# A change to a kernel

A Trainium2 kernel in raw Bass. Each change is traced through the code before it is run; then its result is given, and at the end why.

## The inputs

From the reference program:

~~~python
D_MODEL = 1024
BATCH = 1
SEQ = 256
DEPTH = 2
N_A = DEPTH // 2
N_B = DEPTH - N_A
N_META = 16
POOL_WINDOWS = (2, 4, 8, 16)
N_POOL_GROUPS = len(POOL_WINDOWS)
POOL_GROUP_DIM = D_MODEL // N_POOL_GROUPS
MAX_WINDOW = max(POOL_WINDOWS)
N_HEADS = 8
QK_NOPE_DIM = 128
QK_ROPE_DIM = 64
V_HEAD_DIM = 128
Q_LORA_RANK = 384
KV_LORA_RANK = 256
ROPE_THETA = 10000.0
ATTN_SCALE = (QK_NOPE_DIM + QK_ROPE_DIM) ** -0.5
Q_BLOCK = 128
N_EXPERT_GROUPS = 4
EXPERTS_PER_GROUP = 8
N_EXPERTS = N_EXPERT_GROUPS * EXPERTS_PER_GROUP
TOP_K_IN_GROUP = 2
D_EXPERT = 256
MOE_GROUP_ROWS = 256
RMS_EPS = 1e-6
NEG_INF = -1e30
D_FF = 2816
NORM_EPS = 1e-6
NSA_HEADS = 8
NSA_KV_HEADS = 2
NSA_GROUP = NSA_HEADS // NSA_KV_HEADS
NSA_HEAD_DIM = 64
CMP_BLOCK = 32
CMP_STRIDE = 16
SEL_BLOCK = 64
SEL_TOPK = 16
WINDOW = 512
FORCE_SCORE = 1e4
SSD_HEADS = 16
SSD_HEAD_DIM = 64
SSD_D_INNER = SSD_HEADS * SSD_HEAD_DIM
SSD_GROUPS = 2
SSD_STATE = 128
SSD_CONV = 4
SSD_CHUNK = 128
SSD_NORM_EPS = 1e-5
def setup_inputs(seed=0):
    out = dict(first_inputs(seed))
    for name, value in second_inputs(seed + 1).items():
        if name != "x":
            out[name + "_2"] = value
    return out
def setup_inputs(seed=0):
    import zlib
    import numpy as np
    out = dict(_drawn_inputs(seed))
    spreads = {}
    factors = {'b_q_norm': 3.362,
     'router_g_bias': 3.202,
     'a_cmp_pe_k_2': 191.128,
     'a_cmp_pe_v_2': 8.0,
     'c_w1_2': 8.0,
     'c_w2_2': 8.0,
     'c_ln_b_2': 5.739,
     'c_k_k_2': 7.438}
    for name, (base, spread) in spreads.items():
        noise = np.random.default_rng([zlib.crc32(name.encode()), seed]).standard_normal(out[name].shape)
        drawn = base * np.exp(spread * noise) if base else spread * noise
        out[name] = __import__('jax').numpy.asarray(drawn.astype(out[name].dtype))
    for name, factor in factors.items():
        out[name] = (out[name] * factor).astype(out[name].dtype)
    return out
~~~

## The kernel

This version passes the check below. Parts that the changes do not touch are left out, as marked.

~~~python
import math
from contextlib import ExitStack
import numpy as np
import concourse.bass as bass
from concourse import mybir
F32 = mybir.dt.float32
F32R = mybir.dt.float32r
ALU = mybir.AluOpType
ACT = mybir.ActivationFunctionType
AX = mybir.AxisListType.X
P = 128
D = 1024
KT = D // P
SEQ = 256
# ... lines 15 to 23 left out
ROPE = 64
V_DIM = 128
# ... lines 26 to 28 left out
N_GROUPS = 4
PER_GROUP = 8
# ... lines 31 to 33 left out
CAP = 32
# ... lines 35 to 38 left out
HD = 64
# ... lines 40 to 51 left out
RC = 32
# ... lines 53 to 58 left out
C_ID, C_ONE, C_CAUSAL, C_TRI, C_ROT, C_HEAD = 0, 128, 256, 384, 512, 640
# ... lines 60 to 62 left out
C_IOTA = C_RWK + 2 * RC
C_HSEL = C_IOTA + 8
# ... lines 65 to 70 left out
def constants():
# ... lines 72 to 83 left out
    inv = (np.float32(10000.0) ** (-np.arange(0, ROPE, 2, dtype=np.float32) / np.float32(ROPE))).astype(np.float32)
# ... lines 85 to 109 left out
SLOTS = 10
UNIT = 2048
# ... lines 112 to 259 left out
    def at(self, n):
        return self.sem, self.base + n
    def one(self):
        self.given += 1
        return self.sem, 1
# ... lines 265 to 269 left out
class Stream:
    def __init__(self, nc, ins):
        self.nc = nc
        with nc.sbuf_tensor("w_rounded", [P, SLOTS, UNIT], F32R) as self.rounded:
# ... lines 274 to 276 left out
        self.units, at = [], {}
# ... lines 278 to 291 left out
        self.slot, self.before, self.turn = [], [], []
# ... lines 293 to 324 left out
        more = ctx.enter_context(self.nc.sbuf_tensor(label, [P, n, UNIT], F32, side="right"))
# ... lines 326 to 344 left out
class Core:
    def __init__(self, nc, ins):
# ... lines 347 to 351 left out
        with nc.sbuf_tensor("rs", [P, 2, L1], F32) as self.rs:
            pass
        self.spread = nc.alloc_sbuf_tensor("spread", [P, 2, L1], F32R)
# ... lines 355 to 357 left out
        self.ps = nc.alloc_psum_tensor("ps", [P, 8, 512], F32)
# ... lines 359 to 363 left out
    def sig(self, name):
        if name not in self.signals:
            self.signals[name] = self.spare.pop() if self.spare else Signal(self.nc, name)
        return self.signals[name].begin()
    def retire(self, *names):
        for name in names:
            self.spare.append(self.signals.pop(name))
# ... lines 371 to 375 left out
    def con(self, at, n=P):
        return self.cst[:, at:at + n]
    def col(self, name, i=0, n=1):
        at = VEC_AT[name] + i
# ... lines 380 to 386 left out
        self.name, self.x, self.store, self.T, self.token_tiles, self.by, self.after, self.onto = name, x, store, T, tiles, by, after, onto
# ... lines 388 to 396 left out
        self.K, self.group = K, group
        self.loads = [(g, b) for g in group for b in range(len(g.loads))]
    def run(self, before, banks=8):
        K, nc, S = self.K, self.K.nc, self.K.stream
# ... lines 401 to 403 left out
        tiles = []
# ... lines 405 to 466 left out
def pool_mixer(K):
    nc, I, S = K.nc, K.ins, K.stream
    gt = KT // POOL_G
    band_unit, w_unit = S.take("pool_band"), S.take("pool_w")
    with ExitStack() as ctx:
# ... lines 472 to 484 left out
        eps_set, squared_a, squared_v, rooted, inverse = (K.sig(n) for n in ("eps_set", "squared", "squared_v", "rooted", "inverse"))
# ... lines 486 to 532 left out
        def _(act):
# ... lines 534 to 540 left out
            nc.scalar.activation(st[:, 1], st[:, 0], ACT.Sqrt, bias=eps, scale=1.0 / D).then_inc(*rooted.one())
# ... lines 542 to 553 left out
        def _(dve):
# ... lines 555 to 562 left out
            dve.wait_ge(*rooted.at(1))
            nc.vector.reciprocal(st[:, 2], st[:, 1]).then_inc(*inverse.one())
# ... lines 565 to 595 left out
REST = 32 + N_META
def moe(K, layer, gain):
    nc, S = K.nc, K.stream
    with ExitStack() as ctx:
# ... lines 600 to 603 left out
        with nc.sbuf_tensor(f"x_all_{layer}", [P, KT + 1, L1], F32) as x_all:
# ... lines 605 to 615 left out
        S.borrowed = [(flat(K.sq), routing["squares_read"]), (flat(K.xn), xn_free.at(1))]
# ... lines 617 to 663 left out
        S.extra, S.borrowed = [], []
def route(K, layer, room, gain, small, gate, pos, count, x, counted, placed, priced, x_taken, xl_made):
# ... lines 666 to 674 left out
    scaled, squared, summed, rooted = K.sig("scaled"), K.sig("squared"), K.sig("summed"), K.sig("rooted")
# ... lines 676 to 680 left out
    sums, lgT = K.rs[:, 0], K.rs[:, 1]
# ... lines 682 to 720 left out
    def scalar(act):
# ... lines 722 to 734 left out
        nc.scalar.activation(small[0:N_META, 2, 20:21], K.ps[0:N_META, 7, AT + 2:AT + 3], ACT.Sqrt, bias=K.eps[0:N_META, eps:eps + 1],
                             scale=1.0 / D).then_inc(*rooted.one())
# ... lines 737 to 748 left out
    def vector(dve, choose_first, copy_first, copy_second, copy_last):
        def do(ins):
            link(dve, K.dve_step, ins)
        v = nc.vector
        S = lambda a, b: small[:, :, a:b]
        groups = lambda ap: ap.rearrange("p t (g e) -> p t g e", g=N_GROUPS)
        of_group = S(12, 16).rearrange("p t (g e) -> p t g e", e=1).to_broadcast([P, 3, N_GROUPS, PER_GROUP])
# ... lines 756 to 763 left out
        dve.wait_ge(*rooted.at(1))
        v.reciprocal(S(21, 22), S(20, 21)).then_inc(*inverse.one())
# ... lines 766 to 775 left out
        v.tensor_tensor(S(0, 4), G, S(8, 9).to_broadcast([P, 3, 4]), ALU.subtract).then_inc(*ex.one())
# ... lines 777 to 783 left out
        do(v.scalar_tensor_tensor(out=S(24, 32), in0=S(40, 48), scalar=NEG, in1=S(24, 32), op0=ALU.mult, op1=ALU.add))
# ... lines 785 to 789 left out
        v.tensor_tensor(groups(mask), in_group(24), of_group, ALU.mult).then_inc(*chosen.one())
# ... lines 791 to 820 left out
        v.tensor_tensor(groups(gate[:]), in_group(32), of_group, ALU.mult).then_inc(*priced.one())
# ... lines 822 to 824 left out
def experts_in_slots(K, layer, ctx, xs, gate, pos, x, placed, x_taken, xl_made, xn_free, gu, dn, gu_done, dn_done):
    nc, S = K.nc, K.stream
# ... lines 827 to 830 left out
    sel, selr = sb("sel", [P, 2, 2, P], F32R), sb("sel_rest", [REST, 2, P], F32R)
# ... lines 832 to 843 left out
    def tensor(pe, first=False):
# ... lines 845 to 880 left out
        def gate_up(i, ks, ahead=False):
            for k in ks:
                pe.wait_ge(*S.arrived(gu[KT * i + k]))
                w = S.buf(gu[KT * i + k])
                for j in range(4):
                    R = slice(j * CAP, (j + 1) * CAP)
# ... lines 887 to 897 left out
        def down(i, halves=(0, 1), ks=range(ET)):
            pe.wait_ge(hidT_made.sem, i + 1)
            for half in halves:
                if i:
                    pe.wait_ge(y_split.sem, 2 * i - 1 + half)
                for k in ks:
                    u = dn[4 * i + 2 * half + k]
                    pe.wait_ge(*S.arrived(u))
                    for j in range(4):
                        R = slice(j * CAP, (j + 1) * CAP)
# ... lines 908 to 1085 left out
    nc, S = K.nc, K.stream
# ... lines 1087 to 1089 left out
    tiles = [flat(buf)[:, n * L1:(n + 1) * L1] for buf in room for n in range(flat(buf).shape[1] // L1)]
# ... lines 1091 to 1205 left out
    nc, S = K.nc, K.stream
# ... lines 1207 to 1262 left out
        last = K.nc.tensor.matmul(out, low[:, w], oh[:, i], start=False, stop=k == HEADS - 1)
    return last
def mla_heads(K, oT, passing, first_parts):
    nc, S = K.nc, K.stream
# ... lines 1267 to 1272 left out
    tiles = [(0, what, i) for what, i in MLA_TILES] + [(p, what, i) for p in (1, 2, 3) for what, i in MLA_TILES_LATER]
    with ExitStack() as ctx:
# ... lines 1275 to 1286 left out
        rs = K.rs[:, 1]
# ... lines 1288 to 1297 left out
        hk_made, hq_made, sq_made, summed, rooted = K.sig("hk_made"), K.sig("hq_made"), K.sig("squared"), K.sig("summed"), K.sig("rooted")
# ... lines 1299 to 1323 left out
        def _(pe):
# ... lines 1325 to 1364 left out
            def turn_tail(i):
                pe.wait_ge(*tail_copied.at(i + 1))
                nc.tensor.transpose(K.ps[:, 4 + tails[i] % 2, V_DIM:2 * V_DIM], lsq[:, i, 0:V_DIM], K.con(C_ID)).then_inc(*tail_turned.one())
# ... lines 1368 to 1393 left out
            for u in range(n + 2):
                if u < n and not (units[u][0] == "head" and units[u][1] % 2):
# ... lines 1396 to 1401 left out
                    if kind == "head":
                        for t, lo, hi in parts:
                            for j in range(2):
                                nc.tensor.matmul(K.ps[:, (u + j) % 2, lo:hi], qn[:, i + j, t * P:(t + 1) * P], kn[:, i + j, 0:hi - lo], start=True, stop=False)
                            for j in range(2):
                                R = slice(j * ROPE, (j + 1) * ROPE)
# ... lines 1408 to 1410 left out
                    else:
                        for j in range(4):
                            nc.tensor.matmul(K.ps[32 * j:32 * j + 32, u % 2, 0:L1], qn[:, 4 * i + j, L1 - 32:], kn[:, 4 * i + j], start=True, stop=False,
                                             tile_position=(0, 32 * j))
                        for j in range(4):
                            R = slice(j % 2 * ROPE, (j % 2 + 1) * ROPE)
                            mm = nc.tensor.matmul(K.ps[32 * j:32 * j + 32, u % 2, 0:L1], qr[R, 2 * i + j // 2, L1 - 32:], kr[R], start=False, stop=True,
                                                  tile_position=(j % 2 * ROPE, 32 * j))
# ... lines 1419 to 1437 left out
                if 1 <= u <= n:
# ... lines 1439 to 1445 left out
                    for at in (64 * i, 64 * i + 32) if kind == "tail" else ():
                        mm = nc.tensor.matmul(K.ps[at:at + N_META, 2 + w % 2, 2 * P:W], Pr[:, w % 3, 2 * P:L1], K.con(C_ID), start=True, stop=True,
                                              tile_position=(0, at))
# ... lines 1449 to 1454 left out
                if u >= 2:
# ... lines 1456 to 1466 left out
                    else:
                        for kt in range(3):
                            for j in range(4):
                                h, at = 4 * i + j, kt * P + 32 * j
                                row = h // 2 * 32 if kt == 2 else 0
                                R, col = slice(row, row + Q_TILES_1[kt][1]), (h % 2 if kt == 2 else h) * V_DIM
# ... lines 1473 to 1481 left out
        def _(act):
            def root(summed, bank, scale, to, made):
                act.wait_ge(*summed.at(1))
                nc.scalar.activation(to, K.ps[:, bank, 0:L1], ACT.Sqrt, bias=K.eps[:, 0:1], scale=scale).then_inc(*made.one())
# ... lines 1486 to 1544 left out
        def _(dve):
# ... lines 1546 to 1582 left out
            dve.wait_ge(*rooted.at(1))
# ... lines 1584 to 1658 left out
class PostNorm:
    def __init__(self, K, gain, factor, rows_at=4):
        self.K, self.gain, self.grow, self.rows_at = K, gain, factor ** -2, rows_at
        K.posts += 1
        sig = lambda name: K.sig(f"post_{name}_{K.posts % 2}")
# ... lines 1664 to 1674 left out
        nc, K = self.K.nc, self.K
# ... lines 1676 to 1682 left out
        nc, K = self.K.nc, self.K
# ... lines 1684 to 1691 left out
    def vector(self, dve):
        nc, K = self.K.nc, self.K
        for t in range(2):
            dve.wait_ge(*self.squared.at(t + 1))
            nc.vector.reciprocal(self.ss[:, 2, t:t + 1], self.ss[:, 1, t:t + 1]).then_inc(*self.inverse.one())
# ... lines 1697 to 1699 left out
        nc, K = self.K.nc, self.K
# ... lines 1701 to 1705 left out
        self.K, self.post, self.free_at, self.eps = K, post, post.rows_at, 1e-6
# ... lines 1707 to 1728 left out
class AfterExperts:
    def __init__(self, K):
        self.K, self.free_at, self.eps = K, 0, 1e-12
        self.squared, self.added, self.summed = K.sig("norm_squared"), K.sig("norm_squared_v"), K.sig("norm_summed")
        self.rooted, self.inverse = K.sig("norm_rooted"), K.sig("norm_inverse")
# ... lines 1734 to 1747 left out
        K, nc = self.K, self.K.nc
# ... lines 1749 to 1751 left out
    def late_scalar(self, act, n, bank):
        K, nc = self.K, self.K.nc
        if 4 <= n < 4 + KT:
            nc.scalar.activation(self.sq[:, n - 4, 0:SEQ], self.src(n - 4), ACT.Square).then_inc(*self.squared.one())
        if n == len(FF_ORDER):
            act.wait_ge(*self.summed.at(1))
            nc.scalar.activation(K.rs[:, 0, 0:SEQ], bank, ACT.Sqrt, bias=K.eps[:, 0:1], scale=1.0 / D).then_inc(*self.rooted.one())
    def late_vector(self, dve, n):
        K, nc = self.K, self.K.nc
# ... lines 1761 to 1764 left out
        if n == len(FF_ORDER):
            dve.wait_ge(*self.rooted.at(1))
# ... lines 1767 to 1770 left out
    def settled(self, pe):
        pe.wait_ge(*self.rooted.at(1))
# ... lines 1773 to 1775 left out
class NormAfterPost:
    def __init__(self, K, post, gain, X):
        self.K, self.post, self.gain, self.X = K, post, gain, X
        self.squared, self.summed, self.rooted = K.sig("norm_squared"), K.sig("norm_summed"), K.sig("norm_rooted")
# ... lines 1780 to 1783 left out
        K, nc = self.K, self.K.nc
# ... lines 1785 to 1789 left out
    def scalar(self, act, between=None):
        K, nc = self.K, self.K.nc
# ... lines 1792 to 1797 left out
        nc.scalar.activation(K.rs[:, 0, 0:SEQ], self.total(), ACT.Sqrt, bias=K.eps[:, 0:1], scale=1.0 / D).then_inc(*self.rooted.one())
    def root(self, dve, between=None):
        K, nc = self.K, self.K.nc
# ... lines 1801 to 1805 left out
        dve.wait_ge(*self.rooted.at(1))
        link(dve, self.inverse, nc.vector.reciprocal(K.rs[:, 1, 0:SEQ], K.rs[:, 0, 0:SEQ]))
    def make(self, dve, k):
        K, nc = self.K, self.K.nc
# ... lines 1810 to 1815 left out
def ffn(K, name, g_in, g_out, entry):
    nc, S = K.nc, K.stream
# ... lines 1818 to 1821 left out
    with ExitStack() as ctx:
# ... lines 1823 to 1831 left out
        rs = K.rs[:, 1, 0:SEQ]
        x_high, x_split, squared, summed = K.sig("x_high"), K.sig("x_split"), K.sig("squared"), K.sig("squares_added")
        totalled, rooted = K.sig("summed"), K.sig("rooted")
# ... lines 1835 to 1842 left out
        last = len(FF_ORDER) - 1
# ... lines 1844 to 1853 left out
        def _(pe):
# ... lines 1855 to 1902 left out
            for n, (what, i) in enumerate(FF_ORDER[0:last]):
# ... lines 1904 to 1910 left out
                if i == 0:
                    pe.wait_ge(*rooted.at(1))
# ... lines 1913 to 1929 left out
        def _(act):
# ... lines 1931 to 1962 left out
            nc.scalar.activation(K.rs[:, 0, 0:SEQ], total, ACT.Sqrt, bias=K.eps[:, root_eps:root_eps + 1], scale=1.0 / D).then_inc(*rooted.one())
# ... lines 1964 to 1978 left out
        def _(dve):
# ... lines 1980 to 1990 left out
            def scale(b):
                dve.wait_ge(*added.at(b + 1))
                nc.vector.tensor_tensor(z[:, b % 2], z[:, b % 2], K.rs[:, 1:2, 0:SEQ].to_broadcast([P, 2, SEQ]), ALU.mult).then_inc(*scaled.one())
# ... lines 1994 to 2017 left out
            dve.wait_ge(*rooted.at(1))
# ... lines 2019 to 2039 left out
def nsa_ssd(K, post, gain, post_gain):
    nc = K.nc
    X = K.xn[:, :, 0:SEQ]
    with ExitStack() as outer:
        joined = outer.enter_context(nc.sbuf_tensor("joined", [P, 2, 512 + SSD_INNER], F32))
        with ExitStack() as ctx:
# ... lines 2046 to 2050 left out
            with ExitStack() as inner:
# ... lines 2052 to 2054 left out
                def lies_under(name, shape):
                    with nc.sbuf_tensor(name, shape, F32R) as under:
# ... lines 2057 to 2072 left out
def project_tokens(K, post, gain, X, qkv, tv):
    nc, S = K.nc, K.stream
# ... lines 2075 to 2077 left out
    bank = lambda n: banks[n % 7]
    total, by_token = K.ps[:, turned, 0:SEQ], K.ps[:, turned, SEQ:SEQ + 2]
    with ExitStack() as ctx:
# ... lines 2081 to 2084 left out
        inv = sb("ab_inv", [P, 2, 2], F32)
# ... lines 2086 to 2094 left out
        squared, added, summed, rooted, inverse = (K.sig(s) for s in ("norm_squared", "squares_added", "norm_summed", "norm_rooted", "norm_inverse"))
# ... lines 2096 to 2171 left out
        def _(act):
# ... lines 2173 to 2198 left out
            nc.scalar.activation(K.rs[:, 0, 0:SEQ], total, ACT.Sqrt, bias=K.eps[:, 0:1], scale=1.0 / D).then_inc(*rooted.one())
# ... lines 2200 to 2206 left out
        def _(dve):
# ... lines 2208 to 2217 left out
            def store(m):
                dve.wait_ge(*made.at(m + 1))
                v.tensor_tensor(qkv[:, m], K.ps[:, bank(m), 0:SEQ], K.rs[:, 1, 0:SEQ], ALU.mult).then_inc(*stored.one())
# ... lines 2221 to 2239 left out
            dve.wait_ge(*rooted.at(1))
# ... lines 2241 to 2251 left out
def branches(K, X, qkv, tv, xbc, z, cv, rows, dta, acs, joined, ahead, WH, XH, XL):
    nc, S = K.nc, K.stream
# ... lines 2254 to 2256 left out
    row = rows[:, 0:3 * SSD_HEADS].rearrange("p (j h) -> p j h", j=3)
# ... lines 2258 to 2272 left out
    with ExitStack() as ctx:
# ... lines 2274 to 2295 left out
        far_turned, far_copied, far_pv, far_out = K.sig("far_turned"), K.sig("far_copied"), K.sig("far_pv"), K.sig("far_out")
# ... lines 2297 to 2318 left out
        def _(pe):
# ... lines 2320 to 2398 left out
            def compress_in(part, parts):
# ... lines 2400 to 2404 left out
                for l in range(CMP_BLOCK * part // parts, CMP_BLOCK * (part + 1) // parts):
                    for v in range(2):
                        for j in range(2):
                            R = slice(64 * v, 64 * v + 64)
# ... lines 2409 to 2464 left out
            for u in range(n + 2):
                if u < n and u % 2 == 0:
# ... lines 2467 to 2469 left out
                    for t, lo, hi in parts:
                        for v in range(NSA_KV):
                            R = slice(64 * v, 64 * v + 64)
# ... lines 2473 to 2580 left out
        def _(dve):
            v = nc.vector
            do = lambda ins: link(dve, K.dve_step, ins)
            bc = lambda ap: ap.to_broadcast([P, 8, N_CMP])
            def rotated(i):
                dve.wait_ge(*rot_made.at(i + 1))
                rot = K.rs[:, i % 2, 0:SEQ]
# ... lines 2588 to 2607 left out
            for j, x in enumerate((roped[:, 4], qkv[:, 5])):
                for a in range(2):
                    last = v.tensor_tensor(xs[:, j, a].rearrange("p (b r) -> p b r", r=half), x.rearrange("p (b r) -> p b r", r=half),
                                           peT[:, j:j + 1, a * half:(a + 1) * half].to_broadcast([P, SEQ // half, half]), ALU.add)
# ... lines 2612 to 2646 left out
            for t in range(2):
                for kv in range(NSA_KV):
                    last = v.scalar_tensor_tensor(out=pc[:, t, 4 * kv:4 * kv + 4], in0=Sf[:, t, kv, :, 0:N_CMP], scalar=scale,
                                                  in1=madd[:, t:t + 1].to_broadcast([P, 4, N_CMP]), op0=ALU.mult, op1=ALU.add)
# ... lines 2651 to 2663 left out
            do(v.reciprocal(pst[:, :, :, 1:2], pst[:, :, :, 0:1]))
            do(v.tensor_tensor(pst[:, :, :, 1:2], pst[:, :, :, 1:2], gates[:].rearrange("p t (h c) -> p t h c", c=3)[:, :, :, 0:1], ALU.mult))
            v.tensor_tensor(both(pc[:]), both(pc[:]), both(pst[:, :, :, 1:2]).to_broadcast([P, 16, N_CMP]), ALU.mult).then_inc(*far_ready.one())
# ... lines 2667 to 2681 left out
            for u in range(n + 3):
# ... lines 2683 to 2693 left out
                if u >= 3:
# ... lines 2695 to 2698 left out
                    do(v.reciprocal(st[:, w % 4, :, 2:3], st[:, w % 4, :, 1:2]))
# ... lines 2700 to 2709 left out
                elif u == 9:
                    dve.wait_ge(*fill_made.at(made_at["decayed"]))
                    v.tensor_tensor(cb[:].rearrange("p c g n -> p (c g) n"), K.ps[:, 7].rearrange("p (x n) -> p x n", x=4),
                                    K.con(C_TRI).rearrange("p (a n) -> p a n", a=1).to_broadcast([P, 4, P]), ALU.mult).then_inc(*cb_taken.one())
                elif u in (11, 14):
                    c = (u - 11) // 3
                    dve.wait_ge(*fill_taken.at(taken_at[f"turn_{2 * c + 1}"]))
                    v.tensor_tensor(hp(xd[:, c]), hp(xt[:, c]), dt[:, c].rearrange("p (h a) -> p h a", a=1).to_broadcast([P, SSD_HEADS, HD]), ALU.mult)
def ssd_chunks(K, cv, z, dta, acs, ahead, chunks, row, normw, joined, name, gain):
    nc, S = K.nc, K.stream
# ... lines 2720 to 2725 left out
    with ExitStack() as ctx:
        def sb(name, shape):
            return ctx.enter_context(nc.sbuf_tensor(name, shape, F32))
        def rounded(label, shape):
            return ctx.enter_context(nc.sbuf_tensor(f"{label}_{K.next()}", shape, F32R))
        xs, xd, bt, cb = ahead
        def sbi(name, shape):
            return chunks.enter_context(nc.sbuf_tensor(name, shape, F32))
# ... lines 2734 to 2744 left out
        gated, rooted = K.sig("gated"), K.sig("rooted")
# ... lines 2746 to 2759 left out
        def _(pe):
            def decays(u):
# ... lines 2762 to 2764 left out
                for j in range(4):
                    h = g * HG + q * 4 + j
                    mm = nc.tensor.matmul(K.ps[:, u % 2, j * P:(j + 1) * P], dta[:, c, h:h + 1].to_broadcast([P, P]), K.con(C_TRI), start=True, stop=True)
# ... lines 2768 to 2796 left out
            def turn(m):
                for j in range(2):
                    for t in range(2):
                        at = (2 * m + j) * P
                        mm = nc.tensor.transpose(turned(m)[:, j, t * P:(t + 1) * P], joined[:, t, at:at + P], K.con(C_ID))
# ... lines 2802 to 2845 left out
        def _(act):
            def squares(c):
# ... lines 2848 to 2853 left out
                nc.scalar.activation(ms[:, c, :, 1:2], ms[:, c, :, 0:1], ACT.Sqrt, bias=K.eps[:, 1:2], scale=1.0 / (HG * HD)).then_inc(*rooted.one())
# ... lines 2855 to 2877 left out
        def _(dve):
            v = nc.vector
            do = lambda ins: link(dve, K.dve_step, ins)
            heads = lambda ap: wide(ap).to_broadcast([P, SSD_HEADS, HD])
            def relative(u):
# ... lines 2883 to 2887 left out
                do(v.tensor_tensor(seg[:, u % 3], K.ps[:, u % 2].rearrange("p (j l) -> p j l", j=4),
                                   wide(acs[:, c, 0, h:h + 4]).to_broadcast([P, 4, P]), ALU.subtract))
                v.tensor_scalar(seg[:, u % 3], seg[:, u % 3], 0.0, None, ALU.min).then_inc(*s_ready.one())
            def weigh(u):
                c, g, q = units[u]
                dve.wait_ge(*e_made.at(u + 1))
                v.tensor_tensor(seg[:, u % 3], seg[:, u % 3], cb[:, c, g:g + 1].to_broadcast([P, 4, P]), ALU.mult).then_inc(*ready.one())
# ... lines 2895 to 2926 left out
            for g in range(SSD_GROUPS):
                last = v.tensor_tensor(hp(off[:, g * 512:(g + 1) * 512]), hp(K.ps[:, 6 + g]),
                                       wide(acs[:, 1, 2, g * HG:(g + 1) * HG]).to_broadcast([P, HG, HD]), ALU.mult)
# ... lines 2930 to 2932 left out
            def normalise(c):
                dve.wait_ge(*rooted.at(c + 1))
                do(v.reciprocal(ms[:, c, :, 0:1], ms[:, c, :, 1:2]))
# ... lines 2936 to 2957 left out
    K.retire("off_read", "rows_normed", "rows_turned")
    return post
def rwkv(K, post, gain, post_gain):
    nc, S = K.nc, K.stream
    flat = lambda buf: buf[:].rearrange("p f t -> p (f t)")
    by_chunk = lambda ap: ap.rearrange("p (c n) -> p c n", c=N_RC)
    with ExitStack() as ctx:
        def sb(name, shape):
            return ctx.enter_context(nc.sbuf_tensor(name, shape, F32))
        def lies_under(name, shape):
            with nc.sbuf_tensor(name, shape, F32R) as under:
# ... lines 2969 to 2977 left out
        with ExitStack() as inner:
            def sbi(name, shape):
                return inner.enter_context(nc.sbuf_tensor(name, shape, F32))
            k, sg, a = (sbi(f"rw_{n}", [P, KT, SEQ]) for n in ("k", "sg", "a"))
            under_kp = lies_under("rw_kp_rounded", [P, KT, SEQ])
            kp = sbi("rw_kp", [P, N_RC, QW])
            ar = sbi("rw_ar", [P, KT, 2, SEQ])
            kk = sbi("rw_kk", [P, KT, SEQ])
            cl = sbi("rw_cl", [P, KT, N_RC])
# ... lines 2987 to 2992 stand in the diff
            nv = [by_chunk(flat(b)[:, 0:2 * D]) for b in (K.xn, K.sq)]
            kv = [(flat(k) if c < 4 else flat(a))[:, c % 4 * 512 + c // 4 * 512:(c % 4 + 1) * 512 + c // 4 * 512] for c in range(N_RC - 1)]
            kv = [x.rearrange("p (f i) -> p f i", i=HD) for x in kv]
            wv = [S.take("c_w_v", j) for j in range(4)]
            rows = S.take("ln_rows")
            gate_units = [S.take("c_g2a"), S.take("c_g2b")]
            rwkv_inverse(K, a, k, r, kk, ar, bp, kp, sc, mix_v, v, g, wv, rows, kv, tm, nv, flat(sg), flat(K.xn), y, st)
            tm = tm.rearrange("p (t u) -> p u t", t=RC)
            rwkv_chunks(K, ar, cl, bp, kv, sc, tm, nv, y, flat(a), flat(sg), low, gate_units, st, kp)
            K.retire("rs_made", "sa_ready_a", "kv_made", "kv_taken", "vc_ready")
# ... lines 3003 to 3006 left out
RW_TILES = [(what, m) for m in range(KT) for what in "wa"] + [("g", 0), ("g", 1)] + [("k", f) for f in range(KT)] + [("r", f) for f in range(KT)]
RW_SPLIT = [("k", f) for f in range(KT)] + [("r", f) for f in range(KT)]
def rwkv_factors(K, norm, r, k, sg, a, kk, ar, cl, low, mix_v, mix_r, under_v, under_r, under_kp):
    nc, S = K.nc, K.stream
    X, xx = norm.X, K.sq[:, :, 0:SEQ]
    c1, c2 = xx, X
    bend, kend = c1, kk
# ... lines 3014 to 3020 stand in the diff
        mix = {"k": mixed[:, 0], "g": mixed[:, 1], "r": mix_r, "v": mix_v}
        with nc.sbuf_tensor("rw_by_mu_rounded", [P, D], F32R) as under_mu:
            pass
        by_mu = ctx.enter_context(nc.sbuf_tensor("rw_by_mu", [P, KT, 2, 64], F32))
        more = ctx.enter_context(nc.sbuf_tensor("rw_w_high", [P, D], F32R))
        by_feat = lambda ap: ap.rearrange("p (f t) -> p f t", t=SEQ)
        x_h = {"k": by_feat(under_v[:, 0:KT * SEQ]), "r": by_feat(under_mix[:, 1])}
# ... lines 3028 to 3032 left out
        raised, summed, rooted = K.sig("squared"), K.sig("summed"), K.sig("rooted")
        edge, shifted, mu_applied = K.sig("edge"), K.sig("shifted"), K.sig("mu_applied")
        inv_in, spread, cum, cexp = K.sig("inv_in"), K.sig("tile_made"), K.sig("exp_asked"), K.sig("exp_done")
# ... lines 3036 to 3059 left out
        def _(pe):
# ... lines 3061 to 3075 left out
            def product(what, m):
# ... lines 3077 to 3080 left out
                if what in "wa":
                    j = "wa".index(what)
                    R = slice(64 * j, 64 * j + 64)
                    pe.wait_ge(*S.arrived(second))
                    pe.wait_ge(*lora_taken.at(j + 1))
                    mm = nc.tensor.matmul(out, S.buf(second)[R, m * P:(m + 1) * P], K.rs[R, j, 0:SEQ], start=True, stop=True)
# ... lines 3087 to 3095 left out
            pe.wait_ge(*S.arrived(first))
            pe.wait_ge(*mu_applied.at(1))
            for kt in range(KT):
                pe.wait_ge(*norm.made.at(kt + 1))
                nc.tensor.matmul(K.ps[:, 4, 0:SEQ], S.buf(first)[:, kt * P:(kt + 1) * P], X[:, kt], start=kt == 0, stop=False)
                pe.wait_ge(*shifted.at(kt + 1))
                mm = nc.tensor.matmul(K.ps[:, 4, 0:SEQ], by_mu[:, kt].rearrange("p j c -> p (j c)"), xx[:, kt], start=False, stop=kt == KT - 1)
            mm.then_inc(*lora_made.one())
# ... lines 3104 to 3109 stand in the diff
                in_three("k", f)
# ... lines 3111 to 3126 stand in the diff
        @block.scalar
        def _(act):
            def high_weight(what, m):
                s = RW_SPLIT.index((what, m))
                if what == "k" and m < 4:
                    act.wait_ge(*S.arrived(unit_of(what, m)))
                if what == "k" and m == 3:
                    act.wait_ge(*lora_made.at(1))
# ... lines 3135 to 3147 left out
            def take(what, m):
# ... lines 3149 to 3156 left out
                else:
                    nc.scalar.copy(k[:, m], ps)
                    last = nc.scalar.activation(kk[:, m], ps, ACT.Copy, scale=K.col("c_k_k_2", m))
                last.then_inc(*taken_a.one())
                if what == "k":
                    act.wait_ge(*taken_a.now())
                    nc.scalar.activation(ar[:, m, 0], kk[:, m], ACT.Square).then_inc(*raised.one())
            norm.scalar(act, first_two)
            high_weight("k", 2)
            act.wait_ge(*lora_made.at(1))
            nc.scalar.activation(K.rs[0:64, 0, 0:SEQ], K.ps[0:64, 4, 0:SEQ], ACT.Tanh).then_inc(*lora_taken.one())
            nc.scalar.copy(K.rs[64:128, 1, 0:SEQ], K.ps[64:128, 4, 0:SEQ]).then_inc(*lora_taken.one())
            for m in range(KT):
# ... lines 3170 to 3175 stand in the diff
            high_mix("r")
            act.wait_ge(*cum.at(1))
            nc.scalar.activation(c2, c1, ACT.Exp, scale=rate).then_inc(*cexp.one())
            link(act, K.act_step, nc.scalar.activation(c1, c1, ACT.Exp, scale=-rate))
            nc.scalar.copy(cl[:], ch(c2)[:, :, :, RC - 1]).then_inc(*cexp.one())
            for f in range(KT):
                take("k", f)
                high_weight(*RW_SPLIT[f + 4])
# ... lines 3184 to 3190 stand in the diff
        def _(dve):
            v_ = nc.vector
            do = lambda ins: link(dve, K.dve_step, ins)
            def receptance(f):
                n = at_tile["r", f]
                dve.wait_ge(*made.at(n + 1))
                link(dve, taken_v, v_.tensor_tensor(ar[:, f, 1], c2[:, f], K.ps[:, n % 4, 0:SEQ], ALU.mult))
                v_.scalar_tensor_tensor(out=r[:, f], in0=ar[:, f, 1], scalar=K.col("c_r_k_2", f), in1=k[:, f], op0=ALU.mult, op1=ALU.mult)
            def to_end(dst, src, f):
# ... lines 3200 to 3205 stand in the diff
                for j, what in enumerate("wa"):
                    mu = K.col("c_mu_2", 8 * RW_MU[what], KT).rearrange("p (k a) -> p k a", a=1).to_broadcast([P, KT, 64])
                    last = v_.tensor_tensor(by_mu[:, :, j], plain[:, :, j], mu, ALU.mult)
                last.then_inc(*mu_applied.one())
                split_weight("k", 0)
            def split_weight(what, m):
                s = RW_SPLIT.index((what, m))
                dve.wait_ge(*w_high.at(s + 1))
                v_.tensor_tensor(low_weight(what, m), full_weight(what, m), high_parts[s], ALU.subtract).then_inc(*w_split.one())
            def split_mix(what):
                for kt in range(KT):
                    dve.wait_ge(*x_high.at(8 * (what == "r") + kt + 1))
                    v_.tensor_tensor(x_l[what][:, kt], mix[what][:, kt], x_h[what][:, kt], ALU.subtract).then_inc(*x_split.one())
            norm.root(dve, apply_mu)
            dve.wait_ge(*edge.at(1))
            def shift(kt):
                dve.wait_ge(*norm.made.at(kt + 1))
                v_.tensor_tensor(xx[:, kt], K.xn[:, kt, 0:SEQ], X[:, kt], ALU.subtract).then_inc(*shifted.one())
# ... lines 3224 to 3229 left out
            for what, kt in RW_MIX_ORDER:
                v_.scalar_tensor_tensor(out=mix[what][:, kt], in0=xx[:, kt], scalar=K.col("c_mu_2", 8 * RW_MU[what] + kt), in1=X[:, kt],
                                        op0=ALU.mult, op1=ALU.add).then_inc(*mix_made.one())
            split_mix("k")
            keep = ar[:, 0, 1]
            do(v_.memset(keep, 1.0))
            do(v_.memset(ch(ar[:, :, 1])[:, 0, :, 0:1], 0.0))
            dve.wait_ge(*mix_made.now())
            dve.wait_ge(*taken_at[at_tile["w", KT - 1]])
            for f in range(KT):
                last = v_.tensor_tensor_scan(c1[:, f], keep, sg[:, f], 0.0, ALU.mult, ALU.add)
# ... lines 3241 to 3244 left out
            for f in range(KT):
                last = v_.tensor_scalar(ar[:, f, 1], a[:, f], 1.0, K.col("c_k_a_2", f), ALU.subtract, ALU.mult)
# ... lines 3247 to 3250 left out
            dve.wait_ge(*cexp.at(2))
            do(v_.tensor_tensor(a[:], a[:], c1, ALU.mult))
            for f in range(KT):
                dve.wait_ge(*taken_at[at_tile["k", f]])
                do(v_.scalar_tensor_tensor(out=k[:, f], in0=ar[:, f, 1], scalar=1.0, in1=k[:, f], op0=ALU.add, op1=ALU.mult))
                last = v_.tensor_tensor(k[:, f], k[:, f], c1[:, f], ALU.mult)
                split_weight(*RW_SPLIT[f + 4])
# ... lines 3258 to 3269 stand in the diff
            split_weight("r", 7)
            dve.wait_ge(*spread.at(1))
            do(v_.tensor_tensor(kk[:], kk[:], K.ps[:, 4:8].rearrange("p b (f t) -> p (b f) t", f=2), ALU.mult))
            do(v_.tensor_tensor(a[:], a[:], kk[:], ALU.mult))
            receptance(2)
            v_.scalar_tensor_tensor(out=ar[:, :, 0, 1:], in0=c2[:, :, 0:SEQ - 1], scalar=-1.0, in1=kk[:, :, 1:], op0=ALU.mult, op1=ALU.mult)
            receptance(3)
            do(v_.tensor_scalar(ch(ar[:, :, 0])[:, :, :, 0:1], ch(kk[:])[:, :, :, 0:1], -1.0, None, ALU.mult))
# ... lines 3278 to 3285 left out
def rwkv_inverse(K, bt, kt, rk, kend, ar, bp, kp, sc, mix_v, v, g, wv, rows, kv, turned, nv, room, room2, y, st):
    nc, S = K.nc, K.stream
    bend = K.sq[:, :, 0:SEQ]
    with ExitStack() as ctx:
        square = lambda ap: ap.rearrange("p (s t) -> p s t", s=RC)
        N, T = square(room[:, 0:RC * RC]), square(room[:, RC * RC:2 * RC * RC])
        prod = square(room2[:, 0:RC * RC])
        plain = room2[:, RC * RC:RC * RC + D + 16].rearrange("p (q n) -> p q n", q=4)
# ... lines 3294 to 3305 left out
        tok = lambda c: slice(c * RC, (c + 1) * RC)
        quad = lambda q: slice(q * RC, (q + 1) * RC)
# ... lines 3308 to 3314 left out
        def _(pe):
            def by_values(n):
# ... lines 3317 to 3320 left out
                for c in (2 * b, 2 * b + 1):
                    for g in range(4):
                        at = c % 2 * QW + g * HD
                        for q in range(4):
                            R = quad(q)
                            mm = nc.tensor.matmul(K.ps[R, nv_bank(n), at:at + HD], sc[R, 4 * c + g, 2 + j], vc[c][R, g * HD:(g + 1) * HD], start=True, stop=True)
                mm.then_inc(*nv_made.one())
            def to_state(chunks):
                for c in chunks:
                    pe.wait_ge(*vc_at(c))
                    for g in range(4):
                        h, par = divmod(g, 2)
                        at = c % 4 * P + h * HD
                        for q in range(4):
                            R = quad(q)
                            mm = nc.tensor.matmul(K.ps[64 * par:64 * par + 64, q, at:at + HD], kp[R, c, g * HD:(g + 1) * HD], vc[c][R, g * HD:(g + 1) * HD],
                                                  start=True, stop=True)
                    mm.then_inc(*kv_made.one())
            def scores(j, src, half):
                if j:
                    pe.wait_ge(*masked.at(half + 1))
                for i in range(8):
                    c, h = 4 * half + i // 2, i % 2
                    for par in range(2):
                        rows = slice(64 * par, 64 * par + 64)
                        at = i * 2 * RC
                        for q in range(4):
                            mm = nc.tensor.matmul(K.ps[quad(q), 2 * half + par, at:at + 2 * RC], src[rows, 4 * h + q, tok(c)], ar[rows, 4 * h + q, :, tok(c)],
                                                  start=True, stop=True)
                mm.then_inc(*made.one())
            def ends(n):
# ... lines 3352 to 3356 left out
                for s in range(2):
                    c = 2 * (n % 4) + s
                    for h in range(2):
                        at = s * QW + h * P
                        for q in range(4):
                            mm = nc.tensor.matmul(K.ps[quad(q), n % 4, at:at + P], src[:, 4 * h + q, tok(c)], K.con(C_ID), start=True, stop=True, tile_position=(0, q * RC))
# ... lines 3363 to 3373 left out
            def bonus(half):
                if half:
                    pe.wait_ge(*v_taken.at(3))
                for f in range(KT):
                    at = f % 4 * 4 + f // 4 * 2
                    mm = nc.tensor.matmul(K.ps[:, bonus_bank(half), at:at + 2], rk[:, f, half * P:(half + 1) * P], K.con(C_HSEL, 2), start=True, stop=True)
                mm.then_inc(*plain_made.one())
            def to_quads(c):
# ... lines 3382 to 3384 left out
                R = quad(c % 4)
                for q in range(4):
                    mm = nc.tensor.matmul(K.ps[quad(q), 4 + c % 2, 0:QW + 4], K.cst[R, C_ID + c % 4 * RC:C_ID + (c % 4 + 1) * RC], plain[R, q],
                                          start=True, stop=True, tile_position=(c % 4 * RC, q * RC))
# ... lines 3389 to 3475 left out
        def _(dve):
# ... lines 3477 to 3479 left out
            vv.memset(T[:].rearrange("p s t -> p (s t)")[:, 0:RC * RC:RC + 1], 1.0)
            def mask_scores(j, half):
                dve.wait_ge(*made.at(2 * j + half + 1))
                to_u = sc[:, 16 * half:16 * half + 16, 2 * j:2 * j + 2].rearrange("p (u r) w t -> p u r w t", r=2)
                for w in range(2):
                    mask = K.con(C_RWK + w * RC, RC).rearrange("p (a b t) -> p a b t", a=1, b=1).to_broadcast([P, 8, 2, RC])
# ... lines 3486 to 3497 left out
            def centre(chunks):
                n = chunks.stop - chunks.start
                of = st[:, 0, 4 * chunks.start:4 * chunks.stop].rearrange("p (c h) a -> p c h a", h=4).to_broadcast([P, n, 4, HD])
                to = centred if chunks.start == 0 else y[:, chunks]
                vv.scalar_tensor_tensor(out=heads(to), in0=of, scalar=-1.0 / HD, in1=heads(v[:, chunks, 0:QW]), op0=ALU.mult, op1=ALU.add).then_inc(*vc_ready.one())
            for t in range(RC - 1):
                if t in mask_at:
                    mask_scores(1, mask_at[t])
                if t == RC - 5:
                    total(slice(0, 4))
                n, m = RC - 1 - t, t + 1
                pr = prod[:].rearrange("p s t -> p (s t)")[:, 0:n * m].rearrange("p (n m) -> p n m", m=m)
                coef = N[:, t + 1:, t:t + 1].to_broadcast([P, n, m])
                do(vv.tensor_tensor(pr, coef, T[:, t:t + 1, 0:m].to_broadcast([P, n, m]), ALU.mult))
# ... lines 3512 to 3519 left out
            bon = v[:, :, QW:].rearrange("p c (h a) -> p c h a", a=1).to_broadcast([P, N_RC, 4, HD])
            do(vv.tensor_tensor(heads(g[:]), heads(v[:, :, 0:QW]), bon, ALU.mult))
            dve.wait_ge(*S.arrived(rows))
            vv.tensor_tensor(g[:], g[:], ln[:, 1:2].to_broadcast([P, N_RC, QW]), ALU.add)
def rwkv_chunks(K, ar, cl, bp, kv, sc, tm, nv, y, room, room2, low, gate_units, st, scratch):
    nc = K.nc
    with ExitStack() as ctx:
        S, Sd = (room2[:, j * KT * HD:(j + 1) * KT * HD].rearrange("p (f i) -> p f i", i=HD) for j in range(2))
# ... lines 3528 to 3534 left out
        quad = lambda q: slice(q * RC, (q + 1) * RC)
# ... lines 3536 to 3542 left out
        def _(pe):
            def read_state(c, j):
                tok = slice(c * RC, (c + 1) * RC)
                for a, par, q in place:
                    rows = slice(64 * par, 64 * par + 64)
                    mm = nc.tensor.matmul(K.ps[quad(q), par, (2 * j + a) * HD:(2 * j + a + 1) * HD], ar[rows, 4 * a + q, j, tok], S[rows, 4 * a + q],
                                          start=True, stop=True)
                return mm
            def gate(c):
                tok = slice(c * RC, (c + 1) * RC)
                for w, x, first in ((ga, low[:, 0, tok], True), (gb, low[0:GATE_LORA - P, 1, tok], False)):
                    for q in range(4):
                        nc.tensor.matmul(K.ps[quad(q), 4 + c, QW:2 * QW], x, w[:, q * QW:(q + 1) * QW], start=first, stop=not first, tile_position=(0, q * RC))
# ... lines 3556 to 3587 left out
        def _(act):
            for c in range(N_RC):
# ... lines 3590 to 3594 left out
                if c == 5:
                    act.wait_ge(*K.act_step.now())
                    nc.scalar.activation(st[:, 1, 0:16], st[:, 0, 0:16], ACT.Sqrt, bias=K.eps[:, 2:3], scale=1.0 / HD)
        @block.vector
        def _(dve):
            vv = nc.vector
            for c in range(N_RC):
                if c:
                    dve.wait_ge(*as_made.at(c))
                    vv.tensor_tensor(of_g(W), of_par[:, :, :, 0], of_g(nv[0][:, c]), ALU.add).then_inc(*w_ready.one())
                    if c < N_RC - 1:
                        link(dve, K.dve_step, vv.tensor_tensor(Sd[:], S[:], cl[:, :, c:c + 1].to_broadcast([P, KT, HD]), ALU.mult))
# ... lines 3607 to 3626 left out
        last = K.nc.scalar.activation(scratch[:, h * HD:(h + 1) * HD], y[:, c, h * HD:(h + 1) * HD], ACT.Square, accum_out=st[:, 0, 4 * c + h])
    last.then_inc(*K.act_step.one())
def rwkv_output(K, y, low, g, rows, st, scratch, gate_units, name, gain):
    nc, S = K.nc, K.stream
    half_c, half_n = N_RC // 2, 2 * N_RC
    with ExitStack() as ctx:
        def rounded(label, shape):
            return ctx.enter_context(nc.sbuf_tensor(f"{label}_{K.next()}", shape, F32R))
        fh, fl = rounded("feat_h", [P, KT, SEQ]), rounded("feat_l", [P, KT, SEQ])
        wh, wl = rounded("out_wh", [P, KT, D]), rounded("out_wl", [P, KT, D])
        root_made = K.sig("rooted")
# ... lines 3638 to 3650 left out
        bank = lambda m: K.ps[:, 6 + m if m < 2 else m - 2]
        tokens = lambda feat, m: feat[:, :, 2 * RC * m:2 * RC * (m + 1)]
# ... lines 3653 to 3657 left out
        wide = lambda j, i: stat(j, i).to_broadcast([P, half_n, HD])
# ... lines 3659 to 3662 left out
        def _(pe):
            def gates(i):
                for s in range(2):
                    of_half = range(i * half_c + s, (i + 1) * half_c, 2)
                    for c in of_half:
                        tok = slice(c * RC, (c + 1) * RC)
                        for q in range(4):
                            R = slice(q * RC, (q + 1) * RC)
                            nc.tensor.matmul(K.ps[R, c // 2, s * QW:(s + 1) * QW], low[:, 0, tok], S.buf(ga)[:, q * QW:(q + 1) * QW],
                                             start=True, stop=False, tile_position=(0, q * RC))
                    for c in of_half:
                        tok = slice(c * RC, (c + 1) * RC)
                        for q in range(4):
                            R = slice(q * RC, (q + 1) * RC)
                            mm = nc.tensor.matmul(K.ps[R, c // 2, s * QW:(s + 1) * QW], low[0:GATE_LORA - P, 1, tok], S.buf(gb)[:, q * QW:(q + 1) * QW],
                                                  start=False, stop=True, tile_position=(0, q * RC))
# ... lines 3679 to 3716 left out
        def _(act):
# ... lines 3718 to 3720 left out
            def root():
                act.wait_ge(*K.act_step.now())
                nc.scalar.activation(stat(1, 1), stat(0, 1), ACT.Sqrt, bias=K.eps[:, 2:3], scale=1.0 / HD).then_inc(*root_made.one())
# ... lines 3724 to 3784 left out
    K = Core(nc, ins)
# ... lines 3786 to 3816 left out
~~~

## The check

Each version is built for the chip and then run in the instruction-level simulator with its race detector on. The run must end, and the outputs must be finite and agree with the reference within bounds. A version can fail by a data race, a semaphore race, a deadlock, NaN or inf, wrong values, a read of memory that it has not written, or a refusal by the build. The simulator fills memory that was never written with NaN and refuses most reads of bytes that still belong to an earlier tile.

## Change 1, to the kernel above

~~~diff
--- before.py
+++ after.py
@@ -2987,6 +2987,7 @@
             by_feat = lambda buf: flat(buf).rearrange("p (k t) -> p k t", t=SEQ)
             mix_v = by_feat(g)
             rwkv_factors(K, NormAfterPost(K, post, gain, K.xn[:, :, 1:SEQ + 1]), r, k, sg, a, kk, ar, cl, low, mix_v, by_feat(kp), under_v, under_r, under_kp)
+            K.retire("heads_set", "heads_turned", "heads_ready")
             bp = sbi("rw_bp", [P, N_RC, QW])
             sc = sbi("rw_sc", [P, 32, 4, RC])
             tm = flat(kk)[:, RC * RC:2 * RC * RC]
@@ -3014,7 +3015,9 @@
     ch = lambda ap: ap.rearrange("p f (c t) -> p f c t", t=RC)
     rate = -math.exp(-0.5)
     with ExitStack() as ctx:
-        inv = ctx.enter_context(nc.sbuf_tensor("rw_inv", [P, 2, 2 * KT], F32))
+        sel = ctx.enter_context(nc.sbuf_tensor("rw_sel", [P, 2, RC], F32))
+        sel_wide, sel_turned, inv = kk[:, 0].rearrange("p (c n) -> p c n", c=2), K.rs[:, 0, 0:SEQ].rearrange("p (c n) -> p c n", c=2), K.rs[:, 1, 0:SEQ]
+        heads_set, heads_turned, heads_ready = K.sig("heads_set"), K.sig("heads_turned"), K.sig("heads_ready")
         with nc.sbuf_tensor("rw_mix_rounded", [P, 2, KT * SEQ], F32R) as under_mix:
             pass
         mixed = ctx.enter_context(nc.sbuf_tensor("rw_mix", [P, 2, KT, SEQ], F32))
@@ -3104,6 +3107,10 @@
             for m in range(KT):
                 product("w", m)
                 product("a", m)
+            pe.wait_ge(*heads_set.at(1))
+            for c in range(2):
+                mm = nc.tensor.transpose(K.ps[:, 5, c * P:(c + 1) * P], sel_wide[:, c], K.con(C_ID))
+            mm.then_inc(*heads_turned.one())
             product("g", 0)
             product("g", 1)
             for f in range(KT):
@@ -3111,16 +3118,16 @@
             in_three("r", 0)
             pe.wait_ge(*raised.at(KT))
             for t in range(2):
-                for f in range(KT):
-                    mm = nc.tensor.matmul(K.ps[:, 6, 2 * KT * t + 2 * f:2 * KT * t + 2 * f + 2], ar[:, f, 0, t * P:(t + 1) * P], K.con(C_HSEL, 2),
-                                          start=True, stop=True)
+                for q in range(4):
+                    mm = nc.tensor.matmul(K.ps[q * RC:(q + 1) * RC, 6, 0:SEQ], sel[:, t], ar[:, 4 * t + q, 0], start=t == 0, stop=t == 1, tile_position=(0, q * RC))
             mm.then_inc(*summed.one())
             in_three("r", 1)
             pe.wait_ge(*inv_in.at(1))
-            for f in range(KT):
-                for t in range(2):
-                    mm = nc.tensor.matmul(K.ps[:, 4 + f // 2, f % 2 * SEQ + t * P:f % 2 * SEQ + (t + 1) * P], ar[:, f, 0, t * P:(t + 1) * P], K.con(C_ID),
-                                          start=True, stop=True)
+            pe.wait_ge(*heads_ready.at(1))
+            for f in (0, 2, 5, 7, 1, 3, 4, 6):
+                R = slice(f % 4 * RC, (f % 4 + 1) * RC)
+                mm = nc.tensor.matmul(K.ps[:, 4 + f // 2, f % 2 * SEQ:(f % 2 + 1) * SEQ], sel_turned[R, f // 4], inv[R], start=True, stop=True,
+                                      tile_position=(f % 4 * RC, 0))
             mm.then_inc(*spread.one())
             for f in range(2, KT):
                 in_three("r", f)
@@ -3170,6 +3177,8 @@
                 take("w", m)
                 take("a", m)
             high_mix("k")
+            act.wait_ge(*heads_turned.at(1))
+            nc.scalar.copy(K.rs[:, 0, 0:SEQ], K.ps[:, 5, 0:SEQ]).then_inc(*heads_ready.one())
             high_weight("k", 3)
             take("g", 0)
             take("g", 1)
@@ -3184,7 +3193,7 @@
             high_weight("r", 4)
             high_weight("r", 5)
             act.wait_ge(*summed.at(1))
-            nc.scalar.activation(inv[:], K.ps[:, 6, 0:4 * KT].rearrange("p (t h) -> p t h", t=2), ACT.Sqrt).then_inc(*rooted.one())
+            nc.scalar.activation(inv, K.ps[:, 6, 0:SEQ], ACT.Sqrt).then_inc(*rooted.one())
             for f in range(6, KT):
                 high_weight("r", f)
         @block.vector
@@ -3200,6 +3209,13 @@
                 end = cl[:, f].rearrange("p (c a) -> p c a", a=1).to_broadcast([P, N_RC, RC])
                 v_.tensor_tensor(ch(dst)[:, f], ch(src)[:, f], end, ALU.mult)
             v_.memset(K.xn[:, :, 0:1], 0.0).then_inc(*edge.one())
+            v_.memset(sel[:], 0.0)
+            do(v_.memset(sel_wide, 0.0))
+            for c in range(2):
+                v_.tensor_copy(sel[:, c, 2 * c:2 * c + 2], K.con(C_HSEL, 2))
+                of_group = sel_wide[:, c].rearrange("p (q n) -> p q n", n=RC)[:, :, 2 * c:2 * c + 2]
+                last = v_.tensor_copy(of_group, K.con(C_HSEL, 2).rearrange("p (a n) -> p a n", a=1).to_broadcast([P, 4, 2]))
+            last.then_inc(*heads_set.one())
             def apply_mu():
                 dve.wait_ge(*S.arrived(first))
                 plain = S.buf(first).rearrange("p (k j c) -> p k j c", k=KT, j=2)
@@ -3258,12 +3274,8 @@
             split_weight("r", 4)
             split_weight("r", 5)
             dve.wait_ge(*rooted.at(1))
-            do(v_.tensor_scalar(inv[:], inv[:], 1e-12, None, ALU.max))
-            do(v_.reciprocal(inv[:], inv[:]))
-            for t in range(2):
-                each = inv[:, t].rearrange("p (f h a) -> p f h a", h=2, a=1).to_broadcast([P, KT, 2, HD])
-                last = v_.tensor_copy(ar[:, :, 0, t * P:(t + 1) * P].rearrange("p f (h d) -> p f h d", h=2), each)
-            last.then_inc(*inv_in.one())
+            do(v_.tensor_scalar(inv, inv, 1e-12, None, ALU.max))
+            v_.reciprocal(inv, inv).then_inc(*inv_in.one())
             receptance(0)
             split_weight("r", 6)
             receptance(1)
~~~

### Trace

1. Hunks in order.
 - `rwkv`: retires three signal names after `rwkv_factors`.
 - Buffers: `rw_inv` (2·16·4 = 128 B) goes; `rw_sel` [128,2,32] (256 B) comes. `sel_wide` is `kk[:, 0]`, `sel_turned` is `K.rs[:, 0, 0:256]`, `inv` is `K.rs[:, 1, 0:256]`. Three signals are opened.
 - PE after the w/a products: wait `heads_set`, two transposes into bank 5, inc `heads_turned`.
 - PE head sums: 8 matmuls into bank 6, columns 0:256, in four column tiles. PE spread: 8 row-tiled matmuls into banks 4-7, after `inv_in` and `heads_ready`.
 - ACT: copies bank 5 to `K.rs[:, 0]`, inc `heads_ready`; the Sqrt now covers [128,256].
 - DVE: builds `sel` and `sel_wide`; the copies into `ar` are gone.

2. Building the selectors. `v_.memset(sel[:], 0.0)` has no link, and `do(v_.memset(sel_wide, 0.0))` follows. Could the copy into `sel[:, 0, 0:2]` overlap the first memset? The Trainium skill (TensorE page) calls the Vector queue strict FIFO, but its VectorE page warns that the per-op DRAIN does not make a same-engine read-after-write safe without a semaphore or an intervening op. Here the linked wait for the later memset stands between them, so both hold. The four copies touch disjoint bytes, and `last.then_inc(*heads_set.one())` sits on the fourth. Shapes: `of_group` for c=0 is [128,4,2] at columns 0:2 of each 32; for c=1 at 2:4. The source, rearranged to [128,1,2], broadcasts to [128,4,2]. Legal.

3. `kk[:, 0]` as scratch. The next visible writer is ACT's `take("k", 0)`: `nc.scalar.activation(kk[:, m], ps, ACT.Copy, ...)`. Can it overwrite the selector before the transpose has read it? ACT first executes `act.wait_ge(*heads_turned.at(1))`, incremented by the second transpose, and `take("k", f)` is later on the same queue. That wait also orders ACT's write behind the DVE writes, since PE had waited on `heads_set`. `kk` is a plain `sbi` tensor, and no printed F32R alias is placed under it.

4. `K.rs[:, 0]`. It holds the Tanh result read by `product("w", m)` through `K.rs[R, j, 0:SEQ]`. The new copy waits on `heads_turned`, and the transposes are issued after all 16 w/a products. Matmuls complete in program order by the TensorE page, so products 0 to 15 have read both halves by then. This closes both `rs` halves: `inv` in half 1 is written only after `summed`, later still. Normalisation also used half 1 in DVE; PE waited `norm.made.at(kt + 1)` up to 8 before `lora_made`, and ACT waited on `lora_made`.

5. Bank 5. Does an earlier reader remain when the transposes write? PE has waited for all eight `norm.made`, and visible tiles of the block live in banks `n % 4` and 4. The layout of the previous post stage is left out. The ACT reader is ordered by `heads_turned`; the next writer, the spread with f=2, comes after `pe.wait_ge(*heads_ready.at(1))`. Products g and k meanwhile use `n % 4`, so no shared bank appears.

6. Head sums by hand. t=0, q=0: `sel[:, 0]` by `ar[:, 0, 0]` gives rows 0,1 of quadrant 0 and zeros in rows 2 to 31. t=0, q=3: f=3 in partitions 96-97. t=1, q=0: f=4 adds zeros to rows 0,1 and its sums in rows 2,3. t=1, q=3: f=7 in 98-99. Could a start clear another group's bits? The zero region is bank × quadrant, and each q has its own quadrant; its one start is at t=0, before its t=1. Column tiles may share a bank. All 128 rows × 256 columns are written, so Sqrt reads nothing unwritten. `sel` is covered by PE's earlier wait on `heads_set`; `ar` by `raised.at(KT)`.

7. The unused rows: sum 0, Sqrt 0, `max` with 1e-12, reciprocal 1e12. Could this become inf or NaN in the spread? 1e12 is finite in fp32, and the transposed selector has exact 0 there, so the product is 0.

8. Spread by hand. `sel_turned[32q+2c+h, c, p]` is the head indicator h of partition p. f=0: R=0:32, c=0, picks rows 0,1, which hold f=0. f=5: q=1, c=1, rows 34,35, which hold f = 4·1+1 = 5. f=7: rows 98,99. Outputs: f=5 in bank 6 columns 256:512, as `K.ps[:, 4:8]` with `(f t)`, f=2, reads them. The square-sum orientation now gives tokens along the free dimension, as the spread needs.

9. Do different row tiles meet in one bank? The order 0,2,5,7,1,3,4,6 gives banks 4,5,6,7,4,5,6,7 and row tiles 0,2,1,3,1,3,0,2. f=1 needs row tile 1, held by f=5, which started after f=0 in bank 4 and completes after it. f=3 needs row tile 3 behind f=7, hence behind f=2. f=4 starts after f=1, hence after f=5 left bank 6. f=6 starts after f=3, hence after f=7 left bank 7. PE completion is in program order, so every pair in a bank is apart. Start partition 96 with `tile_position=(96, ...)` also occurs in `to_quads`, and it matches the operands' start partition as the skill requires.

10. Removed copies into `ar`. The max is linked, the reciprocal carries `inv_in`. PE reads the ACT squares before `summed`; DVE's write to `ar[:, :, 0, 1:]` follows `spread.at(1)`, hence follows those reads. Bank 6: ACT's read ends at `rooted`, DVE waits for it, and PE waits for `inv_in` before writing bank 6 again.

11. Deadlock. DVE sets `heads_set` before `norm.root`. ACT waits for `heads_turned` after `take("a", 7)` and `high_mix("k")`; PE needs only earlier takes to reach the transposes. `heads_ready` needs ACT alone after that. No cycle shows.

12. Signals: one increment each, waited with `at(1)` from their own base, retired after the call. All operands are F32 in SBUF or PSUM on engines that may access them. Growth is 128 B per partition.

13. No fault found. The riskiest new access is the selector in `K.rs[:, 0]` over the Tanh result; `act.wait_ge(*heads_turned.at(1))` closes it. Residual risk lies in unseen uses of bank 5, of `kk` and of `K.rs`. The forecast is that the version should pass.

Verdict before the run: it passes the check (chance of passing: 85 in 100).

### Result

The version failed with a data race.

~~~text
PsumBankConflict: PSUM bank conflict (core 0): PE WRITE(ps) and the earlier PE WRITE(ps) both use PSUM bank 4, partitions 0-31, and nothing orders them: the earlier instruction is PE instruction #6441 and engine PE is only synchronized with PE instructions through #6416. PSUM collision: two Tensor Engine matmuls from different row tiles (stationary operands at SBUF partitions 0 and 32, tiling mode 32x128) write the same PSUM bank quadrant (partitions 0-127 and 0-127) without ordering. The PE array runs different row tiles of one tiling mode concurrently; on trn2 this is NRT error 1004 (PSUM_COLLISION) at 4 or more fp32 columns per matmul and silently wrong sums at 1-2 columns.
Prior Instruction I-20858 :  PE Matmult wait:S[far_turned]>=2 out=[dt.float32@ps_set+2048:[[4096, 128], [1, 256]]] in=[dt.float32@rs_set+272:[[544, 32], [1, 256]], dt.float32@rs_set:[[544, 32], [1, 128]]] start_tensor_calc=True stop_tensor_calc=True tile_size=(32, 128) tile_position=(0, 0) 
Current Instruction I-20862 :  PE Matmult out=[dt.float32@ps_set+2304:[[4096, 128], [1, 256]]] in=[dt.float32@rs_set+17680:[[544, 32], [1, 256]], dt.float32@rs_set+17408:[[544, 32], [1, 128]]] start_tensor_calc=True stop_tensor_calc=True tile_size=(32, 128) tile_position=(32, 0) 
~~~

## Trying a fix

The message names two spread matmuls. `ps_set+2048` is bank 4 column 0, fed from `rs_set+272` in partitions 0-31: f=0. `ps_set+2304` is bank 4 column 256, fed from `rs_set+17680`, that is partition 32 (32·544 = 17408) plus 272: f=1, four matmuls later. The change's destination `4 + f // 2` pairs f=2b with 2b+1, while its `tile_position=(f % 4 * RC, 0)` gives the pair different row tiles. Step 9 relied on in-order completion, but row tiles run concurrently and queue order does not keep their writes to one bank apart; no wait stands between them. Banks 5, 6 and 7 repeat the slip. The repair must separate the tiles by a completion wait or an explicit drain, or by bank. Banks cost no signal: bank `4 + f % 4`, half `f // 4`, with the DVE view permuted to match.

~~~diff
--- before.py
+++ after.py
@@ -3125,7 +3125,7 @@
             pe.wait_ge(*inv_in.at(1))
             pe.wait_ge(*heads_ready.at(1))
-            for f in (0, 2, 5, 7, 1, 3, 4, 6):
+            for f in range(KT):
                 R = slice(f % 4 * RC, (f % 4 + 1) * RC)
-                mm = nc.tensor.matmul(K.ps[:, 4 + f // 2, f % 2 * SEQ:(f % 2 + 1) * SEQ], sel_turned[R, f // 4], inv[R], start=True, stop=True,
+                mm = nc.tensor.matmul(K.ps[:, 4 + f % 4, f // 4 * SEQ:(f // 4 + 1) * SEQ], sel_turned[R, f // 4], inv[R], start=True, stop=True,
                                       tile_position=(f % 4 * RC, 0))
             mm.then_inc(*spread.one())
@@ -3282,5 +3282,6 @@
             split_weight("r", 7)
             dve.wait_ge(*spread.at(1))
-            do(v_.tensor_tensor(kk[:], kk[:], K.ps[:, 4:8].rearrange("p b (f t) -> p (b f) t", f=2), ALU.mult))
+            kk_by_bank = kk[:].rearrange("p (g b) t -> p g b t", g=2)
+            do(v_.tensor_tensor(kk_by_bank, kk_by_bank, K.ps[:, 4:8].rearrange("p b (g t) -> p g b t", g=2), ALU.mult))
             do(v_.tensor_tensor(a[:], a[:], kk[:], ALU.mult))
             receptance(2)
~~~

Banks 4 to 7 now each receive one row tile only: f and f+4 share both bank and tile, so queue order suffices, and their column halves are disjoint. Index f = 4g+b is the same in the destination and in the DVE view. The multiply now has three free dimensions, as the masked multiply in `route` has. No signal or space is added. The remaining risk is a hidden fault in left-out uses of banks, `K.rs` or the recycled signals. Chance of passing: 84 in 100.

The patched version passed the check.

The run confirms that the repaired placement leaves no pair of row tiles unordered in banks 4 to 7, and that the permuted multiply in `kk_by_bank` builds and gives values within bounds. The patch cures the fault: each bank has one row tile, with no added wait. It gives up only the change's interleaved order of `f`; the row-tiled spread stays. The patched version was not run on a chip.

## Why change 1 failed

The deciding rule is in the Trainium skill's PSUM page: different row tiles may not access one bank at the same time, and software must order them. The collision it measured, like the one reported here, is within one bank and quadrant, and each spread output covers all four quadrants. Before the change each spread matmul used all 128 partitions of `ar[:, f, 0, t * P:(t + 1) * P]`, so no two row tiles existed and queue order was enough. The page measured error 1004 at 4 or more columns. Whether this spacing truly overlaps on a chip is not settled.

The trace in hindsight. Step 9 went wrong. It found the right pairs, then closed them with "PE completion is in program order, so every pair in a bank is apart". The Trainium skill's TensorE page shows row tiles starting about 4 ns apart while still ending in order. The step also took `f = 1` to start only once `f = 5` had completed; the page overlaps the drain of one matmul with the fill of the next.

The printed code would have shown it: `4 + f // 2` against `f % 4 * RC` gives two row tiles per bank, and the waits for `inv_in` and `heads_ready` stand before the loop, with none inside it. Step 13's "No fault found" fell with this step. Step 6 was sound, since column tiles may share a bank.

To carry over. When a change row-tiles matmuls, tabulate bank, quadrants, tiling mode and row tile for every matmul: two row tiles of one tiling mode meeting in one quadrant of a bank need a synchronisation between them, and neither disjoint columns, spacing in the issue order, nor in-order completion supplies it.
